# Two-layer transformer encoder with memory attention and feed-forward blocks

A Trainium2 kernel in Tile, and a series of changes to it. Each change is traced through the code, then its result is given.

The kernel takes 256 tokens of 2048 features through two layers of attention and feed-forward work, and splits each fp32 operand into a high and a low `F32R` part so that three matmul products stand for one fp32 product. The work is a list of grains. `run_all` runs them in turn, calls `tick()` after each, and `later(n, fn)` places follow-up steps a number of ticks behind. Weights arrive by DMA, ScalarE and VectorE split them, and TensorE accumulates in PSUM tiles of one bank each. The feed-forward part uses Strassen-like products and takes its row scale from a partial mean square in `guard`, which `inv` corrects afterwards. Tile derives the waits between engines from the order of the code, and tagged tiles share a fixed number of slots.

## The inputs

The reference program's inputs, by name, type and shape:

~~~text
x: float32 [1, 256, 2048]
mem: float32 [1, 256, 2048]
mem_norm: float32 [2048]
attn_norm: float32 [2, 2048]
mlp_norm: float32 [2, 2048]
a_w_in: float32 [1, 2048, 5120]
a_rpb: float32 [1, 12, 15, 31]
b_w_in: float32 [1, 2048, 3072]
b_q_norm: float32 [1, 128]
b_k_norm: float32 [1, 128]
w_mem_kv: float32 [2, 2048, 1024]
w_o: float32 [2, 2048, 2048]
w_up: float32 [2, 2048, 8192]
w_down: float32 [2, 8192, 2048]
final_norm: float32 [2048]
~~~

## The kernel

This version passes the check below. Parts that the changes do not touch are left out, as marked.

~~~python
import math
from contextlib import ExitStack, nullcontext
import numpy as np
import concourse.bass as bass
import concourse.tile as tile
from concourse import mybir
from concourse._compat import with_exitstack
F32 = mybir.dt.float32
F32R = mybir.dt.float32r
BF16 = mybir.dt.bfloat16
AF = mybir.ActivationFunctionType
ALU = mybir.AluOpType
AX = mybir.AxisListType
P = 128
D = 2048
SEQ = 256
NT = SEQ // P
KT = D // P
DFF = 8192
HD = 128
NH = 12
NKV = 4
NMH = 4
GRID_W = 64
WIN_H, WIN_W = 8, 16
ROWS = SEQ // GRID_W
THETA = 10000.0
EPS = 1e-6
SCALE = HD**-0.5
CH = 2048
HALF = CH // 2
FIRST_CHUNKS = 3
UPS = DFF // P
LEAD = 6
RUNS = ((1, 4), (0, 8), (1, 8), (0, 8), (1, 8), (0, 8), (1, 8), (0, 6))
STEPPED = [sum(n for x, n in RUNS if x == q) for q in range(2)]
REST = (2, 0, 1, 3)
GUARD = 2
BY_TRANSFER = 14
MASKED = -1e30
C_COS = 0
C_SIN = C_COS + NT * HD
C_QN = C_SIN + NT * HD
C_KN = C_QN + HD
C_END = C_KN + HD
XW = KT * SEQ
GAINS = 5 * KT
G_MEM, G_A0, G_A1, G_M0, G_M1 = range(5)
NEAR = 160
STEP = SEQ - NEAR
class Work:
    def __init__(self, kind, src, acts, first, begins, last, start, done):
        self.kind, self.src, self.acts = kind, src, acts
        self.first, self.begins, self.last, self.start, self.done = first, begins, last, start, done
        self.early = self.by_halves = False
class Near:
    def __init__(self, x):
        self.x = x
    def part(self, n):
        return self.x[:, n * SEQ : (n + 1) * SEQ].rearrange("p (b i) -> p i b", b=2)
    def out(self, ps):
        return ps.rearrange("p (i b) -> p i b", b=2)
class Far:
    def __init__(self, x, head):
        self.x, self.head = x, head
    def part(self, n):
        return self.x[:, n, :, self.head, :].rearrange("p (b c) j -> p c j b", b=2)
    def out(self, ps):
        return ps.rearrange("p (c j b) -> p c j b", j=32, b=2)
class Grain:
    def __init__(self, run, after=None, load=None, pre=None, prep=None, ahead=(8, 5, 3)):
        self.run, self.after, self.stages, self.ahead = run, after, (load, pre, prep), ahead
@with_exitstack
def encoder_kernel(ctx: ExitStack, tc: tile.TileContext, t: dict, out: bass.AP):
    nc = tc.nc
    pools = {}
    def opened(name, side="left", space=None, bufs=1):
        kw = {"space": space} if space else {}
        manager = tc.tile_pool(name=name, bufs=bufs, side=side, reuse_waits="tile", **kw)
        pools[name] = manager, manager.__enter__()
        return pools[name][1]
    def closed(*names):
        for name in names:
            pools.pop(name)[0].__exit__(None, None, None)
# ... lines 85 to 90 left out
    def open_sums(layer=1):
        for x in ("acc", "att")[:: 1 if layer else -1]:
            setattr(at, x, opened(f"ps_{x}", space=bass.MemoryType.PSUM, bufs=4))
    def open_ring():
        at.ring = opened("ring")
        at.cat = opened("cat")
    def open_work():
        at.work = opened("work", side="right", bufs=2)
# ... lines 99 to 101 left out
    first = const.tile([P, GAINS + NT * D], F32, name="first")
    gains, mem0 = first[:, :GAINS], first[:, GAINS:]
    h = mem0.rearrange("p (a b) -> p a b", a=NT)
    raws = [at.ring.tile([P, CH], F32, tag="raw", bufs=3, name=f"raw{c}") for c in range(FIRST_CHUNKS)]
    def load_mem(j):
        s = slice(GAINS + j * 512 if j else 0, GAINS + (j + 1) * 512)
        nc.sync.dma_start(first[:, s], t["mem_rest"][j - 1] if j else t["mem_first"])
# ... lines 109 to 116 left out
    for c, src in ((FIRST_CHUNKS, t["w_km0"][3]), (FIRST_CHUNKS + 1, t["w_vm0"][0])):
        soon[c] = at.work.tile([P, CH], F32, tag="l4", name="raw_l4")
        for s in [slice(0, HALF), slice(HALF, CH)] if c == FIRST_CHUNKS else [slice(0, CH)]:
            nc.sync.dma_start(soon[c][:, s], src[:, s])
    mhalf, warm = const.tile([P, 8], F32, name="mhalf"), const.tile([P, 1], F32, name="warm")
    ident = const.tile([P, P], F32, name="ident")
    ones = const.tile([P, P], F32, name="ones")
# ... lines 124 to 126 left out
    idle = at.att.tile([P, P], F32, tag="att", name="idle")
    for _ in range(10):
        nc.tensor.matmul(idle, ones, ones, start=True, stop=True)
    def gain(which, k):
        return gains[:, which * KT + k : which * KT + k + 1]
# ... lines 132 to 136 left out
    def halves_of(w):
        tiles = {}
        def load():
            tiles["raw"] = loaded(w.src, "U")
# ... lines 141 to 146 left out
        def prep(hf):
            if hf == 0:
# ... lines 149 to 151 left out
                else:
                    n = box["fourth"] = box.get("fourth", -1) + box["layer"]
                    pool, bufs = (at.work, 1) if 0 <= n < 33 and n % 4 == 3 else (at.ring, 3)
                    tiles["raw"] = pool.tile([P, CH], F32, tag="raw", bufs=bufs, name="raw")
# ... lines 156 to 158 left out
            box["weights"] = split(*tiles[hf], src)
        def run(hf):
            if hf == 0:
                w.start(w)
            hi, lo = tiles.pop(hf)
            if w.kind == "S":
                s_products(w, hf * (KT // 2), KT // 2, hi, lo)
            else:
                for i in range(NT):
                    box["late"] = m_products(w, w.first + 2 * hf, 2, i, hi, lo, w.begins and hf == 0,
                                             w.last and hf == 1)
        def after():
            if w.last:
                w.done(w)
            if w.early == "last":
                to_work()
# ... lines 175 to 180 left out
    def new_half():
        return tuple(at.ring.tile([P, HALF], F32R, tag=x, bufs=4, name=x) for x in ("hi", "lo"))
    pin = tc.keep_in_program_order
    def later(n, fn, *args):
        pending.append((state["tick"] + n, fn, args))
    def tick():
        state["tick"] += 1
        while True:
# ... lines 189 to 192 left out
            due[0][1](*due[0][2])
    def pairs(x):
        return x.rearrange("p (i b) -> p i b", b=2)
    def in_turn(x, begin=0, end=512):
        return x.rearrange("p (b i) -> p i b", b=2)[:, begin // 2 : end // 2, :]
    def m_products(w, k0, nk, i, hi, lo, begins, ends, keep_order=False, part=(0, 512),
                   bank=None):
        acts = w.acts
        ps = pairs(w.ps[i if bank is None else bank][:, part[0] : part[1]])
        for j in range(nk):
            mh, ml = (in_turn(x[:, j * 512 : (j + 1) * 512], *part) for x in (hi, lo))
            ah, al = acts(k0 + j, i)
            st, sp = begins and j == 0, ends and j == nk - 1
            first = nc.tensor.matmul(ps, ah, mh, start=st, stop=False)
            if keep_order:
                pin(first)
            nc.tensor.matmul(ps, ah, ml, start=False, stop=False)
            final = nc.tensor.matmul(ps, al, mh, start=False, stop=sp)
        return final
    def s_products(w, k0, nk, hi, lo):
        products(w.ps, w.acts(), k0, nk, hi, lo)
    def products(ps, acts, k0, nk, hi, lo, keep_order=False):
        for j in range(nk):
            k = k0 + j
            s = slice(j * P, (j + 1) * P)
            parts = [(hi, slice(0, SEQ)), (hi, slice(SEQ, 512)), (lo, slice(0, SEQ))]
            for n, (x, part) in enumerate(parts):
                ins = nc.tensor.matmul(pairs(ps), x[:, s], in_turn(acts[:, k, part], 0, SEQ), start=k == n == 0,
                                       stop=k == KT - 1 and n == 2)
                if keep_order and n == 0:
                    pin(ins)
    def begin():
        box["memT"] = at.cat.tile([P, KT, 512], F32R, tag="cat", name="memT")
# ... lines 226 to 228 left out
        for q in range(4):
            s = slice(q % 2 * 512, q % 2 * 512 + 512)
            def memory(k):
                return split_pair(box["memT"], mem0[:, k * SEQ : (k + 1) * SEQ], G_MEM, k)
            def weights(c):
                if q % 2 == 0:
                    tiles[c] = new_half()
# ... lines 236 to 246 left out
    def run_all():
# ... lines 248 to 263 left out
        for n, g in enumerate(order):
            ahead(n)
            g.run()
            if g.after:
                g.after()
            tick()
    def add_s(src, acts, done, place=None):
        def start(w):
            if place != 1:
                box["ps_s"] = at.acc.tile([P, 512], F32, tag="acc", name="ps_s")
            w.ps = box["ps_s"][:, (place or 0) * SEQ :][:, :SEQ]
        plan.append(Work("S", src, acts, 0, True, True, start, done))
    def add_m(srcs, acts, done, banks=None):
        add_ms([(srcs, done)], acts, [(0, c) for c in range(len(srcs))], banks)
    def parts_of(name):
        return lambda k, i: tuple(box[name][:, k, b * SEQ + i * P : b * SEQ + (i + 1) * P] for b in range(2))
    def add_ms(blocks, acts, order, banks=None):
        ps = {}
        for n, (b, c) in enumerate(order):
            begins = all(o[0] != b for o in order[:n])
            def start(w, b=b, begins=begins):
                if begins:
                    pool, tag = (at.att, "att") if banks and b in banks else (at.acc, "acc")
                    ps[b] = [pool.tile([P, 512], F32, tag=tag, name="ps_m") for _ in range(NT)]
                w.ps = ps[b]
            last = all(o[0] != b for o in order[n + 1 :])
            plan.append(Work("M", blocks[b][0][c], acts, c * 4, begins, last, start, blocks[b][1]))
    def split(dst_hi, dst_lo, src):
        first = nc.scalar.activation(dst_hi, src, AF.Copy)
        return first, nc.vector.tensor_tensor(dst_lo, src, dst_hi.bitcast(F32), op=ALU.subtract)
    def rstd_of(ss, n, name):
        w = ss.shape[-1]
        v = small.tile([P, w], F32, tag="rs_v", name=f"{name}_v")
        nc.vector.tensor_scalar(v, ss, 1.0 / n, EPS, op0=ALU.mult, op1=ALU.add)
        r = small.tile([P, w], F32, tag="rs_r", name=f"{name}_r")
        nc.gpsimd.tensor_tensor(r, v, mhalf[:, :w], op=ALU.pow)
        return r
    def transposed(dst, src, ks, which):
        for a in range(0, len(ks), 2):
            pt = at.att.tile([P, 2, SEQ], F32, tag="att", name="pt_n")
# ... lines 304 to 308 left out
        return last
    def split_pair(dst, src, which, k, by_quarters=False):
        g = gain(which, k)
        hi, lo = dst[:, k, :SEQ], dst[:, k, SEQ:]
        if by_quarters:
            hi, lo = (x.rearrange("p (a j) -> p a j", j=32) for x in (hi, lo))
            src = src.rearrange("p t a j -> p (t a) j")
        first = nc.scalar.activation(hi, src, AF.Copy, scale=g)
        return first, nc.vector.scalar_tensor_tensor(lo, src, g, hi.bitcast(F32), op0=ALU.mult, op1=ALU.subtract)
    def along_free(r, res):
        rows = at.work.tile([P, 4, NT, 32], F32, tag="sc", bufs=3, name="rows")
        nc.vector.transpose(rows, r[:, None, :, None].to_broadcast([P, 4, NT, 32]))
        dst = res.rearrange("p (i a j) -> p i a j", i=NT, a=4)
        for a in range(4):
            nc.gpsimd.dma_start(dst[:, :, a, :], rows[a * 32 : (a + 1) * 32].rearrange("p b i j -> p (b i j)"))
    def summed(ps, name, row, factor=1.0):
        s = at.work.tile([P, SEQ], F32, tag="sum_s", name=f"{name}_s")
        halves = [x.rearrange("p (b i) -> p b i", b=2) for x in (s, row)]
        nc.vector.scalar_tensor_tensor(halves[0], ps.rearrange("p (i b) -> p b i", b=2), factor, halves[1], op0=ALU.mult,
                                       op1=ALU.mult)
        return s
    def attend(qT, kT):
        kT = kT if isinstance(kT, Far) else Near(kT)
        sc_ps = at.att.tile([P, NT, SEQ], F32, tag="att", name="sc_ps")
        for s in range(NT):
            i = NT - 1 - s
            qh, ql = qT[:, i * P : (i + 1) * P], qT[:, SEQ + i * P : SEQ + (i + 1) * P]
            kh, kl = kT.part(0), kT.part(1)
            ps = kT.out(sc_ps[:, s, :])
            nc.tensor.matmul(ps, qh, kh, start=True, stop=False)
            nc.tensor.matmul(ps, qh, kl, start=False, stop=False)
            nc.tensor.matmul(ps, ql, kh, start=False, stop=True)
        sc = at.work.tile([P, NT, SEQ], F32, tag="sc", bufs=3 + box["layer"], name="sc")
        nm = small.tile([P, NT], F32, tag="nm", name="nm")
        sm = small.tile([P, NT], F32, tag="sm", name="sm")
        nc.vector.tensor_reduce(nm, sc_ps, axis=AX.X, op=ALU.max, negate=True)
        for s in range(NT):
            nc.scalar.activation(sc[:, s, :].rearrange("p (b i) -> p b i", b=2),
                                 sc_ps[:, s, :].rearrange("p (i b) -> p b i", b=2), AF.Exp, bias=nm[:, s : s + 1],
                                 accum_out=sm[:, s : s + 1])
        rs = small.tile([P, NT], F32, tag="rs", name="rs")
        box["divided"] = nc.vector.reciprocal(rs, sm)
        for s in range(NT):
            if box["layer"]:
                nc.scalar.activation(sc[:, s, :], sc[:, s, :], AF.Copy, scale=rs[:, s : s + 1])
            else:
                nc.vector.tensor_scalar(sc[:, s, :], sc[:, s, :], rs[:, s : s + 1], None, op0=ALU.mult)
        return sc
    def attend2(sc):
        pt = at.att.tile([P, NT, SEQ], F32, tag="att", name="pt_a")
# ... lines 359 to 362 left out
        pT = at.work.tile([P, 2, NT, SEQ], F32R, tag="pT", bufs=2 + box["layer"], name="pT")
        return pT, split(pT[:, 0], pT[:, 1], pt)
    def far_blocks(src, room):
# ... lines 366 to 370 left out
        for a in range(4):
            nc.sync.dma_start(raw[:, :, a].rearrange("p t k j -> p t (k j)"),
                              blocks[a * 32 : (a + 1) * 32].rearrange("p b t k j -> p (b t k j)"))
        return raw
    def arrived(dst, raw, k0, which):
        for n in range(4):
            split_pair(dst, raw[:, :, :, n], which, k0 + n, by_quarters=True)
    def turned(sc):
        blocks = at.work.tile([P, 4, NT, NT, 32], F32, tag="sc", bufs=3 + box["layer"], name="sc_t")
        for s in range(NT):
            nc.vector.transpose(blocks[:, :, :, NT - 1 - s, :].rearrange("p b k j -> p k b j"),
                                sc[:, s, :].rearrange("p (k i b) -> p k b i", k=NT, b=4))
        pT = at.work.tile([P, 2, 4, NT, NT * 32], F32R, tag="pT", bufs=2 + box["layer"], name="pT_t")
        raw = pT[:, 1].bitcast(F32)
        for a in range(4):
            nc.sync.dma_start(raw[:, a].rearrange("p k c -> p (k c)"),
                              blocks[a * 32 : (a + 1) * 32].rearrange("p b k t j -> p (b k t j)"))
        return pT
    def attend_near(q, k, bias):
        kk = k.rearrange("p (b t) -> p b t", b=2)
        sc = at.work.tile([P, NT, NEAR], F32, tag="sc", bufs=3, name="sc")
        nm = small.tile([P, NT], F32, tag="nm", name="nm")
        sm = small.tile([P, NT], F32, tag="sm", name="sm")
        for i in range(NT):
            ps = at.att.tile([P, 2, SEQ], F32, tag="att", name="sc_ps")
            s = slice(i * STEP, i * STEP + NEAR)
            nc.tensor.matmul(ps[:, 0, :NEAR], q[:, SEQ + i * P : SEQ + (i + 1) * P], kk[:, 0, s], start=True, stop=False,
                             skip_group_check=True)
            nc.tensor.matmul(ps[:, :, :NEAR], q[:, i * P : (i + 1) * P], kk[:, :, s], start=False, stop=True,
                             skip_group_check=True)
            nc.vector.tensor_tensor(sc[:, i, :], ps[:, 0, :NEAR], bias[:, i * NEAR : (i + 1) * NEAR], op=ALU.add)
            nc.vector.tensor_tensor(sc[:, i, :], ps[:, 1, :NEAR], sc[:, i, :], op=ALU.add)
        nc.vector.tensor_reduce(nm, sc, axis=AX.X, op=ALU.max, negate=True)
        for i in range(NT):
            nc.scalar.activation(sc[:, i, :], sc[:, i, :], AF.Exp, bias=nm[:, i : i + 1], accum_out=sm[:, i : i + 1])
        rs = small.tile([P, NT], F32, tag="rs", name="rs")
        nc.vector.reciprocal(rs, sm)
        for i in range(NT):
            nc.vector.tensor_scalar(sc[:, i, :], sc[:, i, :], rs[:, i : i + 1], None, op0=ALU.mult)
        return sc
    def near_rooms():
        box["near_rooms"] = []
        for n in range(2):
            pT = at.work.tile([P, 2, 2 * NEAR], F32R, tag="near", bufs=2, name="pT_n")
            nc.gpsimd.memset(pT[:, 1, P : P + 64].bitcast(F32), 0.0)
            box["near_rooms"].append(pT)
    def turned_near(sc, hd):
        b = at.work.tile([P, 2 * NEAR], F32, tag="sc", bufs=3, name="sc_t")
# ... lines 419 to 431 left out
    def attend3_near(pT, v, head, cat):
        av = at.att.tile([P, 2, SEQ], F32, tag="att", name="av")
# ... lines 434 to 446 left out
        y = at.work.tile([P, SEQ], F32, tag="av_s", name="av_s")
# ... lines 448 to 450 left out
    def halved(pT):
        return pT, split(pT[:, 0], pT[:, 1], pT[:, 1].bitcast(F32))
    def attend3(pT, v, head, cat):
        av = at.att.tile([P, 512], F32, tag="att", name="av")
# ... lines 455 to 470 left out
        box["cat", head] = split(hi, lo, src)
    def attention(jobs, at, gap=1, steps=(0, 1, 3, 4), rest=0):
        def step(n, job, prev):
            qT, kT, bias, v, head, cat = job
            if n == 0:
                res = attend(qT, kT) if bias is None else attend_near(qT, kT, bias)
            elif n == 1 and len(steps) == 4:
                res = turned(prev) if bias is None else turned_near(prev, head)
            elif n < len(steps) - 1:
                res, box["pT", head] = (halved if len(steps) == 4 else attend2)(prev)
            elif bias is not None:
                return attend3_near(prev, v, head, cat)
            else:
                return attend3(prev, v, head, cat)
            results[n, head] = res
        results = {}
        for t in range(len(jobs) + len(steps) - 1):
            for n in range(len(steps)):
                if 0 <= t - n < len(jobs):
                    j = t - n
                    more = rest if n == len(steps) - 1 and j == len(jobs) - 1 else 0
                    later(at + gap * j + steps[n] + more,
                          lambda n=n, job=jobs[j]: step(n, job, results.get((n - 1, job[4]))))
    ssq = [keep.tile([P, NT, 4], F32, name=f"ssq{i}") for i in range(4)]
    def get(name):
        return lambda: box[name]
    def wide(name):
        return keep.tile([P, KT, 512], F32R, tag="wide", name=name)
    def keys(name):
        return at.work.tile([P, NMH * 512], F32R, tag="keys", bufs=1, name=name)
    def by_head(x):
        return x.rearrange("p (a b) -> p a b", a=NMH)
    def values(tag, name, bufs=None):
        return at.work.tile([P, 2, NT, 512], F32R, tag=tag, bufs=bufs, name=name)
    def head_of(v, hd):
        return lambda part, kt: v[:, part, kt, hd * HD : (hd + 1) * HD]
    def put_value(dst, ps, r):
        nc.scalar.activation(dst[:, 0], ps, AF.Copy, scale=r)
        nc.vector.scalar_tensor_tensor(dst[:, 1], ps, r, dst[:, 0].bitcast(F32), op0=ALU.mult, op1=ALU.subtract)
    def put_values(v, ps, scale):
        for i in range(NT):
            put_value(v[:, :, i, :], ps[i], scale[:, i : i + 1])
    mem_k = dram.tile([P, NMH, 512], F32, name="mem_k")
    mem_v = dram.tile([P, NT, 2, 512], F32, name="mem_v")
    def km_done(layer, hd):
# ... lines 516 to 520 left out
        def put(w):
# ... lines 522 to 526 left out
            else:
                k = at.work.tile([P, 512], F32R, tag="b_y2", name="km_w")
# ... lines 529 to 531 left out
    def vm_done(layer):
        def f(w):
# ... lines 534 to 537 left out
            for i in range(NT):
                v = at.work.tile([P, 2, 512], F32R, tag="pT", name="vm_w")
# ... lines 540 to 545 left out
        def load():
            with tc.issue_after(box["load"].ins):
                nc.sync.dma_start(box["km"].bitcast(F32), mem_k)
                for i in range(NT):
                    nc.sync.dma_start(box["vm"][:, :, i, :].bitcast(F32), mem_v[:, i])
# ... lines 551 to 555 left out
    mem_sq = at.work.tile([P, 512], F32, tag="b_o", bufs=3, name="mem_sq")
    def mem_squares(j):
# ... lines 558 to 560 left out
        else:
            y = at.work.tile([P, 512], F32, tag="b_y", name="mem_y")
            pin(nc.scalar.activation(y, m, AF.Square))
            nc.vector.tensor_tensor(mem_sq, mem_sq, y, op=ALU.add)
    def mem_stats():
        pt = at.att.tile([P, 512], F32, tag="att", name="pt_m")
# ... lines 567 to 569 left out
        box["mem_col"] = keep.tile([P, NT], F32, name="mem_col")
        nc.vector.tensor_copy(box["mem_col"], rstd_of(pt[:, :NT], D, "mem"))
        box["mem_row"] = at.work.tile([P, SEQ], F32, tag="mem_row", bufs=1, name="mem_row")
        along_free(box["mem_col"], box["mem_row"])
    def x_load():
        box["xT"] = []
        for a in range(2):
            y = at.work.tile([P, 8, SEQ], F32, tag="l4", name="xT")
# ... lines 578 to 581 left out
    def x_stats():
        ss = small.tile([P, NT], F32, tag="ss0", name="x_ss")
        for i in range(NT):
            for b in range(4):
                sq = at.work.tile([P, 512], F32, tag="b_y", name="sq")
                nc.scalar.activation(sq, h[:, i, b * 512 : (b + 1) * 512], AF.Square, accum_out=ssq[0][:, i, b : b + 1])
        nc.vector.tensor_reduce(ss, ssq[0], axis=AX.X, op=ALU.add)
        box["x_col"] = keep.tile([P, NT], F32, name="x_col")
        nc.vector.tensor_copy(box["x_col"], rstd_of(ss, D, "x"))
        box["x_row"] = at.work.tile([P, SEQ], F32, tag="x_row", bufs=1, name="x_row")
# ... lines 592 to 599 left out
    GH = 4
    def a_v_done(g):
        def f(w):
            box["v", g] = values("l4", "va")
            put_values(box["v", g], w.ps, box["x_col"])
        return f
    def a_q_done(hd):
        def f(w):
            q = at.work.tile([P, 512], F32R, tag="b_y", name="qT")
            s = summed(w.ps, "q", box["x_row"], SCALE)
            split(q[:, :SEQ], q[:, SEQ:], s)
            box["q", hd] = q
        return f
    def a_k_done(hd):
        def f(w):
            k = at.work.tile([P, 512], F32R, tag="b_y2", name="kT")
            s = summed(w.ps, "k", box["x_row"])
            split(k[:, :SEQ], k[:, SEQ:], s)
            b = at.work.tile([P, NT * NEAR], F32, tag="b_o", bufs=3, name="bias")
            nc.sync.dma_start(b, t["bias"][hd])
            attention([(box.pop(("q", hd)), k, b, head_of(box["v", hd // GH], hd % GH), hd, box["cat"])], 1,
                      steps=(0, 1, 3, 4 if hd == NH - 1 else 8 if hd % GH == GH - 1 else 7))
        return f
    def a_qm_done(hd):
        def f(w):
            if hd == 0:
                box["cat"] = at.cat.tile([P, KT, 512], F32R, tag="cat", name="cat0")
                near_rooms()
            q = at.work.tile([P, 512], F32R, tag="b_y", name="qmT")
            s = summed(w.ps, "qm", box["x_row"], SCALE)
            split(q[:, :SEQ], q[:, SEQ:], s)
            attention([(q, box["km"][:, hd, :], None, head_of(box["vm"], hd), NH + hd, box["cat"])], 1)
        return f
    for hd in range(NMH):
        add_s(t["w_aqm"][hd], get("nT"), a_qm_done(hd))
    for g in range(NH // GH):
        add_m([t["w_av"][g * 4 + c] for c in range(4)], parts_of("nT"), a_v_done(g))
        for hd in range(g * GH, (g + 1) * GH):
            add_s(t["w_aq"][hd], get("nT"), a_q_done(hd))
            add_s(t["w_ak"][hd], get("nT"), a_k_done(hd))
    def sum_squares(which, i, nb):
        sq = at.side.tile([P, 512], BF16, tag="junk", bufs=1, name="sq")
        nc.scalar.activation(sq, h[:, i, nb * 512 : (nb + 1) * 512], AF.Square,
                             accum_out=ssq[which][:, i, nb : nb + 1])
    def mean_square(which, n, name):
        s = small.tile([P, NT], F32, tag="ss0", name="ss_t")
        nc.vector.tensor_reduce(s, ssq[which][:, :, :n], axis=AX.X, op=ALU.add)
        v = keep.tile([P, NT], F32, tag=name, name=name)
        nc.vector.tensor_scalar(v, s, 1.0 / (n * 512), EPS, op0=ALU.mult, op1=ALU.add)
        return v
    def past(fn, ins=None):
        a, v = ins or box["ready"]
        with tc.issue_after(a.ins), tc.issue_after(v.ins):
            fn()
    def o_done(layer, nb):
        which = 2 * layer
        def guard():
            box["near"] = mean_square(which, GUARD, "near")
            box["scale"] = keep.tile([P, NT], F32, tag="scale", name="scale")
            nc.gpsimd.tensor_tensor(box["scale"], box["near"], mhalf[:, :NT], op=ALU.pow)
            box["hT"] = wide(f"hT{layer}")
        def begun():
            y = at.side.tile([P, NT, 512], F32, tag="T", bufs=2, name="h_s")
# ... lines 663 to 665 left out
        def scaled(b):
            if b < 2:
                box["room", b] = at.side.tile([P, 2, 1024], F32, tag="b", bufs=3, name="h_t")
                y = box["room", b][:, 0]
            else:
                box["room", b] = at.side.tile([P, 2, 1024], F32, tag="T", bufs=2, name="h_s")
# ... lines 672 to 675 left out
            box["raw", b] = far_blocks(lambda i: y[:, i * 512 : (i + 1) * 512], (box["room", b][:, 1], y))
        def landed(b):
            arrived(box["hT"], box["raw", b], b * 4, (G_M0, G_M1)[layer])
        def inv():
            v = mean_square(which, 4, "full")
            box["inv"] = keep.tile([P, NT], F32, tag="inv", name="inv")
            nc.vector.reciprocal(v, v)
            nc.vector.tensor_tensor(box["inv"], v, box["near"], op=ALU.mult)
            box["ninv"] = keep.tile([P, NT], F32, tag="ninv", name="ninv")
            nc.vector.tensor_scalar(box["ninv"], box["inv"], -1.0, None, op0=ALU.mult)
        def f(w):
# ... lines 687 to 693 left out
            def squares():
                for i in range(NT):
                    sum_squares(which, i, nb)
# ... lines 697 to 699 left out
            if nb == GUARD - 1:
                later(1, guard)
                steps = ((2, scaled, 0), (4, scaled, 1), (5, landed, 0), (6, landed, 1))
            elif nb == 2:
                steps = (3, scaled, 2), (6, landed, 2), (7, begun)
            else:
                steps = ()
            for n, fn, *args in steps:
                later(n, lambda fn=fn, args=args: past(lambda: fn(*args), box["weights"]))
            if nb == 3:
                y = box["begun"]
                for i in range(NT):
                    box["summed"] = nc.vector.scalar_tensor_tensor(y[:, i, :], w.ps[i], box["scale"][:, i : i + 1],
                                                                   y[:, i, :], op0=ALU.mult, op1=ALU.add)
                box["ready"] = transposed(box["hT"], lambda i, k: y[:, i, k % 4 * P : (k % 4 + 1) * P],
                                          list(range(12, KT)), (G_M0, G_M1)[layer])
                later(8, past, add)
                later(10, past, squares)
                later(12, past, inv)
        return f
    def add_o(layer):
# ... lines 721 to 729 left out
    FIRST = ("p3", 6, 0), ("p1", 0, 1), ("p2", 2, 2)
    SECOND = ("p7", 4, 0), ("p6", 5, 1), ("p4", 1, 2), ("p5", 3, 3)
    BANKS = ("p3", "p1", "p5", "p2"), ("up", "p7", "p6", "p4")
    def half_of_side(raw, hf):
        tiles = tuple(at.side.tile([P, HALF], F32R, tag=n, bufs=2, name=n) for n in ("uh", "ul"))
        box.setdefault("splits", []).append(split(*tiles, raw[:, hf * HALF : (hf + 1) * HALF]))
        return tiles
    def loaded(src, tag):
        raw = at.side.tile([P, CH], F32, tag=tag, bufs=2 + (tag == "b"), name=f"raw_{tag}")
        nc.sync.dma_start(raw, src)
        return raw
    def up_grains(layer, m):
        own = {}
        lead = m < LEAD
        def load():
            own["raw"] = loaded(t[f"w_up{layer}"][m], "U")
# ... lines 746 to 748 left out
        def prepared(hf):
            half = 2 * m + hf
            if lead and (half in (2, 4) or half > 4 and half % 3 == 2):
                if half < 5:
                    room = at.side.tile([P, 2, HALF], F32R, tag="b", bufs=3, name="u_b")
                    own[hf] = room[:, 0], room[:, 1]
                else:
                    own[hf] = tuple(at.mlp.tile([P, CH], F32R, tag=x, name=f"u_{x}")[:, :HALF] for x in ("th", "tl"))
# ... lines 757 to 759 left out
        def run(hf):
            if m == hf == 0:
                closed("cat", "ring")
                at.mlp = opened("mlp")
                box["z"] = [at.mlp.tile([P, 4, 512], F32, tag=f"z{q}", name=f"z{q}") for q in range(2)]
                box["z_set"] = set()
            if hf == 0:
                if lead:
                    own["ps"] = at.acc.tile([P, 512], F32, tag="acc", name="ps_u")[:, :SEQ]
                else:
                    own["ps"] = sum_of("up")[:, :SEQ]
            with tc.issue_after(box["late"].ins) if m == hf == 0 else nullcontext():
                products(own["ps"], box["hT"], hf * (KT // 2), KT // 2, *own.pop(hf), keep_order=not lead)
        def after():
            squared(layer, m, own["ps"])
# ... lines 775 to 777 left out
    def squared(layer, m, ps):
        e = m % 2
        if e == 0:
            box["c"] = at.mlp.tile([P, 8, P], F32, tag="c", bufs=2, name="c")
# ... lines 782 to 788 left out
        if pair >= max(STEPPED):
            a = at.mlp.tile([P, 2, 4, P], F32R, tag="a", bufs=6, name="a_p")
            split(a[:, 0], a[:, 1], c[:, :4])
        else:
# ... lines 793 to 795 left out
            a = at.mlp.tile([P, 2, 7, P], F32R, tag="a", bufs=6, name="a_s")
            split(a[:, 0], a[:, 1], c[:, 1:])
            if pair >= min(STEPPED):
                n = pair - min(STEPPED)
                if n == 0:
                    box["a_0"] = at.mlp.tile([P, max(STEPPED) - min(STEPPED), 2, P], F32R, tag="a", bufs=6, name="a_0")
# ... lines 802 to 813 left out
    def down_grains(layer, n, begins, ends, sooner):
        q, j = STEPS[n]
        both = layer == 0 and n >= len(STEPS) - BY_TRANSFER
        sooner = sooner or both
        own = {}
        def load():
            own["b"] = at.side.tile([P, 4, 512], F32, tag="b", bufs=3, name="b")
            nc.sync.dma_start(own["b"].rearrange("p a b -> p (a b)"),
                              t[f"w_pair{layer}"][j * 2 + q])
        def behind(fn, far=4):
            return (lambda: past(fn, box["splits"][-far])) if n < 2 else fn
        def pre():
            b, s = own["b"], at.side.tile([P, 4, 512], F32, tag="T", bufs=2, name="t")
            own["t"] = s
            if both:
                nc.scalar.activation(s[:, ::3, :], b[:, 3, None, :].to_broadcast([P, 2, 512]), AF.Copy)
                nc.gpsimd.dma_start(s[:, ::3, :], b[:, :2, :], accum_op=ALU.add)
                return
            nc.scalar.activation(s[:, 3, :], b[:, 3, :], AF.Copy)
            nc.gpsimd.dma_start(s[:, 3, :], b[:, 1, :], accum_op=ALU.add)
            with tc.issue_after(box["made"].ins) if n == 2 else nullcontext():
                box["t3"] = nc.vector.tensor_tensor(s[:, 0, :], b[:, 3, :], b[:, 0, :], op=ALU.add)
            pre_rest()
        def pre_rest():
            b, s = own["b"], own["t"]
            first = nc.vector.tensor_tensor(s[:, 1, :], s[:, 0, :], b[:, 1, :], op=ALU.add)
            nc.vector.tensor_tensor(s[:, 2, :], s[:, 1, :], b[:, 2, :], op=ALU.add)
            if both:
                box["t3"] = first
        def prep_first():
            own["first"] = tuple(at.mlp.tile([P, 3 * 512], F32R, tag=x, name=x) for x in ("bh", "bl"))
            b = own["b"][:, :3].rearrange("p a b -> p (a b)")
            if sooner:
                with tc.issue_after(box["t3"].ins):
                    split(*own["first"], b)
            else:
                split(*own["first"], b)
        def prep_second():
            own["second"] = tuple(at.mlp.tile([P, CH], F32R, tag=x, name=x) for x in ("th", "tl"))
            split(*own["second"], own["t"].rearrange("p a b -> p (a b)"))
        def run(which, products):
            if n == 0 and which == "first":
                open_strassen(layer)
            hi, lo = own.pop(which)
            a = box["a", j]
            for name, ai, bi in products:
                if begins:
                    sum_of(name)
                ps = pairs(box["ps"][name])
                mh, ml = (in_turn(x[:, bi * 512 : (bi + 1) * 512]) for x in (hi, lo))
                ins = nc.tensor.matmul(ps, a[:, 0, ai, :], mh, start=begins, stop=False)
                pin(ins)
                nc.tensor.matmul(ps, a[:, 0, ai, :], ml, start=False, stop=False)
                nc.tensor.matmul(ps, a[:, 1, ai, :], mh, start=False, stop=ends)
        def after(products):
            if ends:
                for name, _, _ in products:
                    taken(q, name)
        def after_second():
            after(SECOND)
            if ends:
                box["z_set"].add(q)
            if ends and j == STEPPED[q] - 1:
                folded(q, n == len(STEPS) - 1)
        return [Grain(lambda: run("first", FIRST), lambda: after(FIRST), load, behind(pre), behind(prep_first, 4 if n else 1),
                      (12, 8, 4) if sooner else (12, 5, 4)),
                Grain(lambda: run("second", SECOND), after_second, None, pre_rest if both else None, behind(prep_second),
                      SOON if both else SOONER)]
    def open_strassen(layer):
        closed(*[x for x in reversed(list(pools)) if x in ("ps_acc", "ps_att")])
        at.sums = opened("ps_sums", space=bass.MemoryType.PSUM)
        first, second = BANKS
        box["ps"], box["unused"] = {}, set()
        for x in first + second if layer else second[::-1] + first:
            box["ps"][x] = at.sums.tile([P, 512], F32, tag=x, name="ps_u" if x == "up" else x)
            box["unused"].add(x)
    def sum_of(name):
        if name in box["unused"]:
            box["unused"].remove(name)
        else:
            box["ps"][name] = at.sums.tile([P, 512], F32, tag=name, name="ps_u" if name == "up" else name)
        return box["ps"][name]
    def columns_of(i, q, b):
        return h[:, i, q * 1024 + b * 512 : q * 1024 + (b + 1) * 512]
    def add_scaled(hs, src, factor):
        nc.vector.scalar_tensor_tensor(hs, src, factor, hs, op0=ALU.mult, op1=ALU.add)
    def taken(q, name):
# ... lines 901 to 910 left out
    DIRECT = {"p2": (1, 0), "p3": (1, 1), "p4": (0, 0)}
    SHARED = ("p1", "p5", "p6", "p7")
    def folded(q, last):
        z1, z5, z6, z7 = (box["z"][q][:, n, :] for n in range(4))
        inv, ninv = box["inv"], box["ninv"]
        def add(d, x, y, op=ALU.add):
            return lambda: nc.vector.tensor_tensor(d, x, y, op=op)
        def out(i, b, z, factor):
            return lambda: add_scaled(columns_of(i, q, b), z, factor[:, i : i + 1])
        for n, fn in enumerate((out(1, 0, z1, inv), add(z6, z6, z1, ALU.subtract), add(z7, z6, z7, ALU.subtract),
                                add(z6, z6, z5, ALU.subtract), out(1, 1, z6, inv), out(0, 0, z7, inv), add(z7, z7, z5, ALU.subtract),
                                out(0, 1, z7, ninv))):
            later(1 + n // 2 if last else (0, 8, 10, 12, 14, 16, 18, 21)[n] + 1, lambda fn=fn: past(fn, box["splits"][-2]))
    def plain_grains(layer, nb, at_chunk):
# ... lines 925 to 928 left out
        def load(c):
            own[c] = loaded(t[f"w_plain{layer}"][at_chunk + c], "Ub"[(at_chunk + c) % 2])
        def prep(c, hf):
            if (at_chunk + c) % 2 == 0:
                own[c, hf] = half_of_side(own[c], hf)
            else:
                own[c, hf] = tuple(at.mlp.tile([P, HALF], F32R, tag="bt"[hf] + x, name=f"{x}_p") for x in "hl")
                box["rest"] = split(*own[c, hf], own[c][:, hf * HALF : (hf + 1) * HALF])
        PIECES = [(c, hf, (2 - nc_ + c) * 4 + hf * 2, 2) for c in range(nc_) for hf in range(2)]
        def begin():
# ... lines 939 to 941 left out
            w.ps = [at.acc.tile([P, 512], F32, tag="acc", name="ps_m") for _ in range(NT)]
            if last:
                w.ps.append(at.acc.tile([P, 512], F32, tag="acc", name="ps_m"))
        def run(n):
            if last:
                return
            c, hf, k0, nk = PIECES[n]
            if n == 0:
                begin()
            for i in range(NT):
                m_products(w, k0, nk, i, *own[c, hf], n == 0, n == len(PIECES) - 1)
        def after():
            if not last:
                w.done(w)
                return
            begin()
            for i, bank, part in ((0, 0, (0, 512)), (1, 1, (0, 256)), (1, 2, (256, 512))):
                for n, (c, hf, k0, nk) in enumerate(PIECES):
                    m_products(w, k0, nk, i, *own[c, hf], n == 0, n == len(PIECES) - 1, keep_order=True, part=part,
                               bank=bank)
                w.done(w, i, bank, *part)
# ... lines 963 to 965 left out
    SOON, SOONER = (8, 5, 4), (8, 8, 4)
    STEPS = steps_of_runs()
# ... lines 968 to 979 left out
    def load_gf():
        box["gf"] = keep.tile([P, D], F32, tag="wide", name="gf")
        nc.sync.dma_start(box["gf"], bass.AP(tensor=t["gf"].tensor, offset=t["gf"].offset, ap=[[0, P], [1, D]]))
# ... lines 983 to 986 left out
    def down_done(layer, nb):
        def f(w):
# ... lines 989 to 998 left out
            def turn():
                if n == 1:
                    both = at.mlp.tile([P, 2, 1024], F32, tag=f"z{1 - RUNS[-1][0]}", name="n_z")
                    room = both[:, 0], both[:, 1]
                else:
                    room = [at.side.tile([P, 1024], F32, tag="T", bufs=2, name="n_t") for _ in range(2)]
                box["raw", nb] = far_blocks(lambda i: h[:, i, nb * 512 : (nb + 1) * 512], room)
            def come():
                arrived(box["nT"], box["raw", nb], nb * 4, G_A1)
# ... lines 1008 to 1013 left out
            else:
# ... lines 1015 to 1018 left out
                def norm():
                    box["rstd"] = keep.tile([P, NT], F32, name="rstd1")
# ... lines 1021 to 1024 left out
    def finish(w, i, bank, begin, end):
        def mean(src, before):
            m = small.tile([P, 1], F32, tag="rs_v", name="fin_v")
# ... lines 1028 to 1033 left out
        if begin:
            m = small.tile([P, 1], F32, tag="rs_v", name="fin_v")
            sq = at.side.tile([P, 3, 512], F32, tag="T", bufs=2, name="sq_t")[:, 0, : end - begin]
            nc.vector.tensor_tensor_reduce(sq, hs, hs, 1.0 / D, box["mean"], ALU.mult, ALU.add, m)
        else:
            q = small.tile([P, 1], F32, tag="ss0", name="ss_f")
            sq = at.side.tile([P, 512], BF16, tag="junk", bufs=1, name="sq")
            nc.scalar.activation(sq[:, begin:end], hs, AF.Square, accum_out=q)
        if begin == 0:
            s = small.tile([P, 1], F32, tag="rs_r", name="ss_t")
            nc.vector.tensor_reduce(s, ssq[3][:, i, :3], axis=AX.X, op=ALU.add)
            v = small.tile([P, 1], F32, tag="rs_v", name="fin_v")
# ... lines 1046 to 1051 left out
        r = small.tile([P, 1], F32, tag="rs_r", name="fin_r")
# ... lines 1053 to 1061 left out
    def rope_tables(name, c, factor=1.0):
        cst = box["cst"]
        g = cst[:, c : c + HD]
        cg = at.work.tile([P, NT, HD], F32, tag="cos", bufs=1, name=f"cos_{name}")
        sg = at.work.tile([P, NT, HD], F32, tag="sin", bufs=1, name=f"sin_{name}")
# ... lines 1067 to 1076 left out
    def rope_load():
        box["cst"] = at.work.tile([P, C_END], F32, tag="l4", name="cst")
        pin(nc.sync.dma_start(box["cst"], t["cst"]))
        later(4, rope_tables, "k", C_KN)
    def heads_T(src, nh, dst):
        for a in range(0, nh, 2):
            pt = at.att.tile([P, 2, SEQ], F32, tag="att", name="pt_h")
# ... lines 1084 to 1088 left out
    def room_of_head(name):
        return at.work.tile([P, 1024], F32, tag="pT", bufs=3, name=name)
    def keys_far(src, dst):
        far_blocks(lambda i: src[i], (room_of_head("h_b"), dst[:, 1].bitcast(F32).rearrange("p c k j -> p (c k j)")))
# ... lines 1093 to 1095 left out
    def queries_far(src):
        box["q_raw"] = far_blocks(lambda i: src[i], (room_of_head("h_b"), room_of_head("h_r")))
# ... lines 1098 to 1100 left out
    def normed_heads(w, behind=None):
        cg, sg = box["rope"]
        outs = []
        for i in range(NT):
            y2 = at.work.tile([P, 4, HD], F32, tag="b_y2", name="b_y2")
            ss = small.tile([P, 4], F32, tag="b_ss", name="b_ss")
# ... lines 1107 to 1111 left out
            y = at.work.tile([P, 4, HD], F32, tag="b_y", name="b_y")
            for j in range(4):
                nc.scalar.activation(y[:, j, :], w.ps[i][:, j * HD : (j + 1) * HD], AF.Copy, scale=r[:, j : j + 1])
            o = at.work.tile([P, 4, HD], F32, tag="b_o", bufs=2, name="b_o")
# ... lines 1116 to 1138 left out
    def b_q_done(blk):
        def f(w):
            outs = normed_heads(w, None)
            qT = at.work.tile([P, 4, 512], F32R, tag="l4", name="qT1")
# ... lines 1143 to 1151 left out
    def b_qm_done(w):
        outs = []
        rs = small.tile([P, NT], F32, tag="mx", name="qm_s")
        nc.vector.tensor_scalar(rs, box["rstd"], SCALE, None, op0=ALU.mult)
        for i in range(NT):
            y = at.work.tile([P, 4, HD], F32, tag="b_y", name="b_ym").rearrange("p a b -> p (a b)")
            nc.scalar.activation(y, w.ps[i], AF.Copy, scale=rs[:, i : i + 1])
            outs.append(y)
        qT = at.work.tile([P, 4, 512], F32R, tag="l4", name="qmT1")
        box["cat"] = at.cat.tile([P, KT, 512], F32R, tag="cat", name="cat1")
        later(1, queries_far, outs)
        later(3, queries_split, qT)
        attention([(qT[:, j, :], box["km"][:, j, :], None, head_of(box["vm"], j), NH + j, box["cat"])
                   for j in range(NMH)], 3, 2, (0, 1, 3, 5))
    def blocks(nb):
        return [t["w_b"][nb * 4 + c] for c in range(4)]
    def to_work():
# ... lines 1169 to 1201 left out
def chunks_left(nb):
    return range((STEPPED[nb // 2] - min(STEPPED)) // 2, (DFF // P // 2 - min(STEPPED)) // 2)
def evens_first(x):
    return x.reshape(*x.shape[:-1], 256, 2).swapaxes(-1, -2).reshape(x.shape)
def s_chunks(w):
    n = w.shape[1] // P
    return np.ascontiguousarray(w.reshape(KT, P, n, P).transpose(2, 1, 0, 3)).reshape(n, P, CH)
# ... lines 1209 to 1220 left out
def by_feature(x):
    return np.ascontiguousarray(x.T.reshape(KT, P, SEQ).transpose(1, 0, 2)).reshape(P, XW)
def by_blocks(x):
    return np.ascontiguousarray(x.reshape(P, -1, 512).transpose(1, 0, 2))
def columns(v):
    return np.ascontiguousarray(v.reshape(KT, P).T)
TOKENS = np.arange(SEQ).reshape(ROWS, GRID_W).T.reshape(-1)
# ... lines 1228 to 1247 left out
def kernel(**inputs):
# ... lines 1249 to 1255 left out
    def by_tile(x):
        return x.reshape(NT, P, HD).transpose(1, 0, 2).reshape(P, NT * HD)
# ... lines 1258 to 1287 left out
    t = {
        n: nc.dram_tensor(f"in_{n}", v.shape, mybir.dt.from_np(v.dtype), kind="ExternalInput").ap()
        for n, v in arrays.items()
    }
    out = nc.dram_tensor("out_0", (SEQ, D), F32, kind="ExternalOutput").ap()
# ... lines 1293 to 1299 left out
~~~

## The check

Each version is built for the chip and then run in the instruction-level simulator with its race detector on. The run must end, and the outputs must be finite and agree with the reference within bounds. A version can fail by a data race (a PSUM bank conflict among them), a semaphore race, a deadlock, NaN or inf, wrong values, a read of memory that it has not written, or a refusal by the build. The simulator fills memory that was never written with NaN and refuses most reads of bytes that still belong to an earlier tile. Tile gives a tile its slot at its first write; tiles of one tag take their slots in the order in which the code first writes them, while other ready work may be reordered; a deadlock over slots is found when the kernel is built.

## Change 1, to the kernel above

This one passes the check and is taken as given; a later change starts from it.

~~~diff
--- before.py
+++ after.py
@@ -210,7 +210,16 @@
             final = nc.tensor.matmul(ps, al, mh, start=False, stop=sp)
         return final
     def s_products(w, k0, nk, hi, lo):
-        products(w.ps, w.acts(), k0, nk, hi, lo)
+        (products if w.ps.shape[-1] == SEQ else products_of_both)(w.ps, w.acts(), k0, nk, hi, lo)
+    def products_of_both(ps, acts, k0, nk, hi, lo, keep_order=False):
+        for j in range(nk):
+            k, s = k0 + j, slice(j * P, (j + 1) * P)
+            x = acts[:, k, :].rearrange("p (n b i) -> p n i b", n=2, b=2)
+            ins = nc.tensor.matmul(pairs(ps[:, :SEQ]), lo[:, s], x[:, 0], start=k == 0, stop=False, skip_group_check=True)
+            if keep_order:
+                pin(ins)
+            nc.tensor.matmul(ps.rearrange("p (n i b) -> p n i b", n=2, b=2), hi[:, s], x, start=False, stop=k == KT - 1,
+                             skip_group_check=True)
     def products(ps, acts, k0, nk, hi, lo, keep_order=False):
         for j in range(nk):
             k = k0 + j
~~~

## Change 2, on top of change 1

~~~diff
--- before.py
+++ after.py
@@ -35,8 +35,7 @@
 RUNS = ((1, 4), (0, 8), (1, 8), (0, 8), (1, 8), (0, 8), (1, 8), (0, 6))
 STEPPED = [sum(n for x, n in RUNS if x == q) for q in range(2)]
 REST = (2, 0, 1, 3)
-GUARD = 2
-BY_TRANSFER = 14
+GUARD = 3
 MASKED = -1e30
 C_COS = 0
 C_SIN = C_COS + NT * HD
@@ -280,7 +279,7 @@
         def start(w):
             if place != 1:
                 box["ps_s"] = at.acc.tile([P, 512], F32, tag="acc", name="ps_s")
-            w.ps = box["ps_s"][:, (place or 0) * SEQ :][:, :SEQ]
+            w.ps = box["ps_s"] if place == "both" else box["ps_s"][:, (place or 0) * SEQ :][:, :SEQ]
         plan.append(Work("S", src, acts, 0, True, True, start, done))
     def add_m(srcs, acts, done, banks=None):
         add_ms([(srcs, done)], acts, [(0, c) for c in range(len(srcs))], banks)
@@ -333,6 +332,11 @@
     def summed(ps, name, row, factor=1.0):
         s = at.work.tile([P, SEQ], F32, tag="sum_s", name=f"{name}_s")
         halves = [x.rearrange("p (b i) -> p b i", b=2) for x in (s, row)]
+        if ps.shape[-1] > SEQ:
+            y = at.work.tile([P, SEQ], F32, tag="sum_y", name=f"{name}_y")
+            nc.scalar.activation(y, ps[:, SEQ:], AF.Copy)
+            nc.vector.tensor_tensor(y, ps[:, :SEQ], y, op=ALU.add)
+            ps = y
         nc.vector.scalar_tensor_tensor(halves[0], ps.rearrange("p (i b) -> p b i", b=2), factor, halves[1], op0=ALU.mult,
                                        op1=ALU.mult)
         return s
@@ -708,13 +712,9 @@
                 squares()
             if nb == GUARD - 1:
                 later(1, guard)
-                steps = ((2, scaled, 0), (4, scaled, 1), (5, landed, 0), (6, landed, 1))
-            elif nb == 2:
-                steps = (3, scaled, 2), (6, landed, 2), (7, begun)
-            else:
-                steps = ()
-            for n, fn, *args in steps:
-                later(n, lambda fn=fn, args=args: past(lambda: fn(*args), box["weights"]))
+                for n, fn, *args in ((2, scaled, 0), (3, scaled, 1), (5, scaled, 2), (4, landed, 0), (5, landed, 1),
+                                     (7, landed, 2), (7, begun)):
+                    later(n, lambda fn=fn, args=args: past(lambda: fn(*args), box["weights"]))
             if nb == 3:
                 y = box["begun"]
                 for i in range(NT):
@@ -822,8 +822,6 @@
         return tuple(a[:, b, block, :] for b in range(2))
     def down_grains(layer, n, begins, ends, sooner):
         q, j = STEPS[n]
-        both = layer == 0 and n >= len(STEPS) - BY_TRANSFER
-        sooner = sooner or both
         own = {}
         def load():
             own["b"] = at.side.tile([P, 4, 512], F32, tag="b", bufs=3, name="b")
@@ -833,22 +831,13 @@
             return (lambda: past(fn, box["splits"][-far])) if n < 2 else fn
         def pre():
             b, s = own["b"], at.side.tile([P, 4, 512], F32, tag="T", bufs=2, name="t")
-            own["t"] = s
-            if both:
-                nc.scalar.activation(s[:, ::3, :], b[:, 3, None, :].to_broadcast([P, 2, 512]), AF.Copy)
-                nc.gpsimd.dma_start(s[:, ::3, :], b[:, :2, :], accum_op=ALU.add)
-                return
             nc.scalar.activation(s[:, 3, :], b[:, 3, :], AF.Copy)
             nc.gpsimd.dma_start(s[:, 3, :], b[:, 1, :], accum_op=ALU.add)
             with tc.issue_after(box["made"].ins) if n == 2 else nullcontext():
                 box["t3"] = nc.vector.tensor_tensor(s[:, 0, :], b[:, 3, :], b[:, 0, :], op=ALU.add)
-            pre_rest()
-        def pre_rest():
-            b, s = own["b"], own["t"]
-            first = nc.vector.tensor_tensor(s[:, 1, :], s[:, 0, :], b[:, 1, :], op=ALU.add)
+            nc.vector.tensor_tensor(s[:, 1, :], s[:, 0, :], b[:, 1, :], op=ALU.add)
             nc.vector.tensor_tensor(s[:, 2, :], s[:, 1, :], b[:, 2, :], op=ALU.add)
-            if both:
-                box["t3"] = first
+            own["t"] = s
         def prep_first():
             own["first"] = tuple(at.mlp.tile([P, 3 * 512], F32R, tag=x, name=x) for x in ("bh", "bl"))
             b = own["b"][:, :3].rearrange("p a b -> p (a b)")
@@ -886,8 +875,7 @@
                 folded(q, n == len(STEPS) - 1)
         return [Grain(lambda: run("first", FIRST), lambda: after(FIRST), load, behind(pre), behind(prep_first, 4 if n else 1),
                       (12, 8, 4) if sooner else (12, 5, 4)),
-                Grain(lambda: run("second", SECOND), after_second, None, pre_rest if both else None, behind(prep_second),
-                      SOON if both else SOONER)]
+                Grain(lambda: run("second", SECOND), after_second, None, None, behind(prep_second), SOONER)]
     def open_strassen(layer):
         closed(*[x for x in reversed(list(pools)) if x in ("ps_acc", "ps_att")])
         at.sums = opened("ps_sums", space=bass.MemoryType.PSUM)
~~~

The change sets `GUARD` to 3, schedules `scaled`, `landed` and `begun` from that block, drops the `BY_TRANSFER` path and adds a "both" width to `add_s` and `summed`. Two things are to be checked: whether `ssq`, `box["scale"]` and `box["begun"]` are written before their readers up to `nb == 3`, and whether the "b" and "T" slots come free for later tiles without a circular wait.

In `f`, `squares()` stands above `if nb == GUARD - 1:`, so block 2 fills column 2 of `ssq[which]` before `guard`, one tick later, reads the first three. `guard` writes `box["scale"]` and makes `box["hT"]`. `scaled` follows at ticks 2, 3 and 5, each `landed` two ticks behind its own, and `begun` at 7. A block's 16 `k` come as four works (`c * 4`) in two halves, eight grains with one `tick()` each, and the base already put `begun` seven ticks behind `nb == 2`, so `nb == 3` finds `box["begun"]` made. Writers precede readers.

Tag "b" has three slots; `scaled(0)` and `scaled(1)` take two, freed by their `landed`; the two `u_b` tiles of `prepared` leave a slot for them in either order. Tag "T" has two; `scaled(2)` and `begun` take them, freed by `landed(2)` and the `transposed` call. In the feed-forward part, "T" of step n+2 waits for `prep_second` of step n, which waits for "th" and "tl", freed by step n-1's matmuls. "b" of step n+3 waits for `pre` and `prep_first` of step n; the first needs "T", the second "bh" and "bl", freed likewise.

These waits lead to earlier steps, and layer 1 already took this path in every step, since `both` asked for `layer == 0`; no circle closes. No `add_s` call passes "both".

Verdict: it passes the check.

Result: the version passed the check.

## Change 3, on top of change 2

~~~diff
--- before.py
+++ after.py
@@ -340,7 +340,7 @@
         nc.vector.scalar_tensor_tensor(halves[0], ps.rearrange("p (i b) -> p b i", b=2), factor, halves[1], op0=ALU.mult,
                                        op1=ALU.mult)
         return s
-    def attend(qT, kT):
+    def attend(qT, kT, factor=None):
         kT = kT if isinstance(kT, Far) else Near(kT)
         sc_ps = at.att.tile([P, NT, SEQ], F32, tag="att", name="sc_ps")
         for s in range(NT):
@@ -355,10 +355,13 @@
         nm = small.tile([P, NT], F32, tag="nm", name="nm")
         sm = small.tile([P, NT], F32, tag="sm", name="sm")
         nc.vector.tensor_reduce(nm, sc_ps, axis=AX.X, op=ALU.max, negate=True)
+        if factor is not None:
+            for s in range(NT):
+                nc.scalar.activation(nm[:, s : s + 1], nm[:, s : s + 1], AF.Copy, scale=factor[:, s : s + 1])
         for s in range(NT):
             nc.scalar.activation(sc[:, s, :].rearrange("p (b i) -> p b i", b=2),
                                  sc_ps[:, s, :].rearrange("p (i b) -> p b i", b=2), AF.Exp, bias=nm[:, s : s + 1],
-                                 accum_out=sm[:, s : s + 1])
+                                 scale=1.0 if factor is None else factor[:, s : s + 1], accum_out=sm[:, s : s + 1])
         rs = small.tile([P, NT], F32, tag="rs", name="rs")
         box["divided"] = nc.vector.reciprocal(rs, sm)
         for s in range(NT):
@@ -395,9 +398,10 @@
                                 sc[:, s, :].rearrange("p (k i b) -> p k b i", k=NT, b=4))
         pT = at.work.tile([P, 2, 4, NT, NT * 32], F32R, tag="pT", bufs=2 + box["layer"], name="pT_t")
         raw = pT[:, 1].bitcast(F32)
+        queue = nc.gpsimd if box["layer"] else nc.sync
         for a in range(4):
-            nc.sync.dma_start(raw[:, a].rearrange("p k c -> p (k c)"),
-                              blocks[a * 32 : (a + 1) * 32].rearrange("p b k t j -> p (b k t j)"))
+            queue.dma_start(raw[:, a].rearrange("p k c -> p (k c)"),
+                            blocks[a * 32 : (a + 1) * 32].rearrange("p b k t j -> p (b k t j)"))
         return pT
     def attend_near(q, k, bias):
         kk = k.rearrange("p (b t) -> p b t", b=2)
@@ -644,12 +648,12 @@
             attention([(q, box["km"][:, hd, :], None, head_of(box["vm"], hd), NH + hd, box["cat"])], 1)
         return f
     for hd in range(NMH):
-        add_s(t["w_aqm"][hd], get("nT"), a_qm_done(hd))
+        add_s(t["w_aqm"][hd], get("nT"), a_qm_done(hd), "both")
     for g in range(NH // GH):
         add_m([t["w_av"][g * 4 + c] for c in range(4)], parts_of("nT"), a_v_done(g))
         for hd in range(g * GH, (g + 1) * GH):
-            add_s(t["w_aq"][hd], get("nT"), a_q_done(hd))
-            add_s(t["w_ak"][hd], get("nT"), a_k_done(hd))
+            add_s(t["w_aq"][hd], get("nT"), a_q_done(hd), "both")
+            add_s(t["w_ak"][hd], get("nT"), a_k_done(hd), "both")
     def sum_squares(which, i, nb):
         sq = at.side.tile([P, 512], BF16, tag="junk", bufs=1, name="sq")
         nc.scalar.activation(sq, h[:, i, nb * 512 : (nb + 1) * 512], AF.Square,
~~~

The change passes "both" for the `w_aqm`, `w_aq` and `w_ak` products, gives `attend` an optional `factor`, and issues the transfers of `turned` from `nc.gpsimd` in layer 1. Two things are to be checked: whether columns `SEQ:` of `ps_s` hold only the current product when `summed` reads them, and whether the `nc.gpsimd` transfers fill `pT[:, 1]` before `halved` reads it.

With "both", `start` makes a new `ps_s` of 512 fp32, 2 KiB, one bank. At `k == 0` the `start` matmul writes 256 columns on 128 partitions. The Trainium skill, page "PSUM — Partial Sum Buffer", says that such a matmul clears the written bits of the whole bank in the quadrants it writes. The second matmul, without `start`, spans 512 columns: it adds in columns 0 to 255 and overwrites 256 to 511. For `k` 1 to 15 both halves add. `summed` runs from `w.done` after the last half, so columns `SEQ:` hold only this product.

In `turned`, each of four transfers moves 32 × 512 elements into `raw[:, a]`, which is 128 × 128; together they fill all 512 columns of `pT[:, 1]`. `halved` reads `pT[:, 1].bitcast(F32)`, the same bytes, so Tile makes both instructions of `split` wait for all four completions, whichever queue issued them. The copies are fp32 to fp32.

`step` calls `attend(qT, kT)` without `factor`, so its scale stays 1.0.

Verdict: it passes the check.

Result: the version passed the check.

## Change 4, to the kernel above

~~~diff
--- before.py
+++ after.py
@@ -699,13 +699,9 @@
                 squares()
             if nb == GUARD - 1:
                 later(1, guard)
-                steps = ((2, scaled, 0), (4, scaled, 1), (5, landed, 0), (6, landed, 1))
-            elif nb == 2:
-                steps = (3, scaled, 2), (6, landed, 2), (7, begun)
-            else:
-                steps = ()
-            for n, fn, *args in steps:
-                later(n, lambda fn=fn, args=args: past(lambda: fn(*args), box["weights"]))
+                for n, fn, *args in ((2, scaled, 0), (3, scaled, 1), (5, scaled, 2), (4, landed, 0), (5, landed, 1),
+                                     (7, landed, 2), (7, begun)):
+                    later(n, lambda fn=fn, args=args: past(lambda: fn(*args), box["weights"]))
             if nb == 3:
                 y = box["begun"]
                 for i in range(NT):
~~~

The change schedules all calls of `scaled`, `landed` and `begun` from the block `nb == GUARD - 1`, with `GUARD` still 2, and removes the separate steps of `nb == 2`. Two things are to be checked: whether columns 1024 to 1535 of `h` hold their final sum when `scaled(2)` reads them, and whether the "T" tiles of `scaled(2)` and `begun` keep their slots until their last readers.

`GUARD` is 2, so the whole list now hangs on `nb == 1`, and `(5, scaled, 2)` runs five ticks after that block. Columns 1024 to 1535 of `h` receive their product in the `f` of `nb == 2`. A block's 16 `k` come as four works (`c * 4`) in two halves, eight grains with one `tick()` each, so that in layer 0 `f` runs eight ticks after `nb == 1`. There `scaled(2)` stands three ticks earlier in the code and reads `h` without the attention output. Tile orders the later write behind this read, so there is no race, only an old value.

`landed(2)`, at tick 7, puts that value into `box["hT"]` for `k` 8 to 11. `products` sums over all 16 `k`, so each of its feed-forward sums in layer 0 takes wrong terms at four `k`.

Tag "T" has two slots, one for `scaled(2)` and one for `begun`. `landed(2)` reads the first, and `nb == 3` adds its own product into the second and passes it to `transposed`. The slots hold, but the feed-forward result added to `h` is wrong.

Verdict: it gives wrong values.

Result: the version gave wrong values.

~~~text
output 0 (1, 256, 2048): relative error 3.794e-01 (under 2e-2 is asked for); farthest at (0, 8, 1617): -4.316868782043457 for 2.430495023727417
~~~
